# A change to a kernel

A Trainium2 kernel in raw Bass. Each change is traced through the code before it is run; then its result is given, and at the end why.

## The inputs

From the reference program:

~~~python
D_MODEL = 1024
BATCH = 1
SEQ = 1024
DEPTH = 1
DEC_BATCH = 8
DEC_SEQ = 1
PAST_LEN = 4096
PAGE_SIZE = 128
HEAD_DIM = 64
N_HEADS = D_MODEL // HEAD_DIM
MIX_WIDTH = N_HEADS * HEAD_DIM
NSA_HEADS = N_HEADS // 2
SB_HEADS = N_HEADS - NSA_HEADS
NSA_KV_HEADS = 2
NSA_GROUP = NSA_HEADS // NSA_KV_HEADS
CMP_BLOCK = 32
CMP_STRIDE = 16
CMP_HIDDEN = 2 * HEAD_DIM
SEL_BLOCK = 64
N_SEL = 16
N_LOCAL_FORCED = 2
WINDOW = 512
Q_BLOCK = 128
SEL_Q_BLOCK = 64
D_FF = ((8 * D_MODEL + 3 * 256 - 1) // (3 * 256)) * 256
ROPE_THETA = 10000.0
EPS = 1e-6
NEG = -1e30
Q_NSA_W = NSA_HEADS * HEAD_DIM
KV_NSA_W = 3 * 2 * NSA_KV_HEADS * HEAD_DIM
GATE_W = 3 * NSA_HEADS
SB_W = 3 * SB_HEADS * HEAD_DIM
OFF_KV = Q_NSA_W
OFF_GATE = OFF_KV + KV_NSA_W
OFF_SB = OFF_GATE + GATE_W
PROJ_W = OFF_SB + SB_W
kernel_name = 'hymba_nsa_stickbreaking_decode_step'
~~~

The reference program's inputs, by name, type and shape:

~~~text
x_prompt: float32 [1, 1024, 1024]
x_sample: float32 [8, 1, 1024]
cache_nsa_kv: float32 [1, 320, 128, 4, 2, 64]
cache_sb_kv: float32 [1, 320, 128, 2, 8, 64]
state_nsa_window: float32 [1, 8, 512, 2, 2, 64]
page_table: int32 [8, 32]
g_attn: float32 [1, 1024]
w_in: float32 [1, 1024, 2840]
g_q: float32 [1, 64]
g_k: float32 [1, 3, 64]
w_cmp1_k: float32 [1, 2048, 128]
w_cmp2_k: float32 [1, 128, 64]
pe_cmp_k: float32 [1, 32, 64]
w_cmp1_v: float32 [1, 2048, 128]
w_cmp2_v: float32 [1, 128, 64]
pe_cmp_v: float32 [1, 32, 64]
g_out_nsa: float32 [1, 8, 64]
g_out_sb: float32 [1, 8, 64]
w_out: float32 [1, 1024, 1024]
g_ffn: float32 [1, 1024]
w_gate_up: float32 [1, 1024, 5632]
w_down: float32 [1, 2816, 1024]
~~~

## The kernel

This version passes the check below. Parts that the changes do not touch are left out, as marked.

~~~python
import math
from contextlib import ExitStack
import numpy as np
import concourse.bass as bass
from concourse import mybir
F32 = mybir.dt.float32
F32R = mybir.dt.float32r
BF16 = mybir.dt.bfloat16
I32 = mybir.dt.int32
U32 = mybir.dt.uint32
ALU = mybir.AluOpType
ACT = mybir.ActivationFunctionType
AX = mybir.AxisListType
P = 128
D = 1024
SEQ = 1024
NB = 8
PAST = 4096
PAGE = 128
NPAGE = PAST // PAGE
# ... lines 21 to 27 left out
PROJ = 2840
KT = D // P
TILES = SEQ // P
NCP = (SEQ - 32) // 16 + 1
NCS = (PAST + 1 - 32) // 16 + 1
NBLK = PAST // 64
# ... lines 34 to 36 left out
SCALE = HD ** -0.5
COLS = [(0, 512), (512, 1024), (1024, 1304), (1304, 1816), (1816, 2328), (2328, 2840)]
GATE0, SBQ0, SBK0 = 1280, 1304, 1816
# ... lines 40 to 42 left out
def constants():
# ... lines 44 to 46 left out
    rot = np.stack([np.cos(ang), np.cos(ang), -np.sin(ang), np.sin(ang)], 1).astype(np.float32)
# ... lines 48 to 54 left out
    cmask = cmask.reshape(TILES, P, 64).transpose(1, 0, 2)
# ... lines 56 to 78 left out
    return {
        "c_rot": rot.reshape(TILES + 1, P, 128), "c_ident": np.eye(P, dtype=np.float32),
# ... lines 81 to 83 left out
def project(nc, io, g):
    with ExitStack() as ctx:
        sb = lambda n, s, t=F32: ctx.enter_context(nc.sbuf_tensor(n, s, t))
        ps = lambda n, s, t=F32: ctx.enter_context(nc.psum_tensor(n, s, t))
        sem = lambda n: g["sem"](n)
        KR, PR, NPG = 6, 4, NB * NPAGE
        g["z_s"] = io["h_s"][0:2 * P].rearrange("(p a) n -> p (a n)", p=P)
        w = sb("w_in_sb", [P, KT, PROJ])
        x = sb("x_sb", [P, 2, D])
        xT = sb("xT_sb", [P, 2, KT, P])
        pj = sb("proj_sb", [P, 2, PROJ])
        junk = sb("squares_sb", [P, D])
        ss = sb("ss_sb", [P, 2, 3])
        eps = sb("eps", [P, 1])
        graw = sb("gates_raw", [P, TILES + 1, 24])
        rot = sb("rot_sb", [P, TILES + 1, 2, HD])
        gat = sb("g_attn_col", [P, KT])
        gqk = sb("g_qk_sb", [P, 14, HD])
# ... lines 102 to 108 left out
        ts_hi = sb("turned_hi", [P, 14, P], F32R)
        ts_lo = sb("turned_lo", [P, 14, P], F32R)
        ts = sb("turned_sample", [P, 14, NB])
        zd = sb("z_all", [P, NB, NH, NPAGE])
# ... lines 113 to 118 stand in the diff
        pp = ps("pp", [P, 4, 512])
        pt = ps("pt", [P, 2, 512])
        w_loaded = [sem(f"w_loaded{c}") for c in range(6)]
        c_loaded, gat_loaded, table_loaded = sem("c_loaded"), sem("gat_loaded"), sem("table_loaded")
        x_loaded = [sem("x_loaded0"), sem("x_loaded1")]
        q_loaded = [sem("q_rows_loaded0"), sem("q_rows_loaded1")]
        k_loaded = [sem(f"key_page_loaded{r}") for r in range(KR)]
        x_rooted, x_rstd, x_turned, x_ready, eps_set = map(sem, ("x_rooted", "x_rstd", "x_turned", "x_ready", "eps_set"))
# ... lines 127 to 142 stand in the diff
                def load(n):
                    R, u = rows(n), n % 2
                    if n >= 2:
                        eng.wait_ge(x_rooted, n - 1)
                        eng.wait_ge(x_turned, 2 * (n - 1))
                    src = io["x_prompt"][0, (n - 1) * P:n * P, :] if n else io["x_sample"].rearrange("b t d -> (b t) d")
                    eng.dma_start(x[0:R, u, :], src).then_inc(x_loaded[u], 16)
                def key_page(m):
                    b, p = divmod(m, NPAGE)
                    if p == 0:
                        if b >= 2:
                            eng.wait_ge(multiplied, (b - 1) * NPAGE)
                        eng.dma_start(qb[:, b % 2], io["sbq_s"][b:b + 1, :].rearrange("o n -> (o n)").partition_broadcast(P)).then_inc(q_loaded[b % 2], 16)
                    if m >= KR:
# ... lines 157 to 187 stand in the diff
                eng.wait_ge(kv_stored, 32 * NTILE)
                eng.wait_ge(sb_stored, 16 * NTILE)
                eng.wait_ge(ts_stored, 32 * TILES)
                eng.wait_ge(sample_stored, 16)
            @block.gpsimd
            def _(eng):
                def multiply(m):
                    b, p = divmod(m, NPAGE)
                    if p == 0:
                        eng.wait_ge(q_loaded[b % 2], 16 * (b // 2) + 16)
                    eng.wait_ge(k_loaded[m % KR], 16 * (m // KR) + 16)
# ... lines 199 to 204 stand in the diff
            def _(eng):
                def square(n):
                    R, u = rows(n), n % 2
                    eng.wait_ge(x_loaded[u], 16 * (n // 2 + 1))
                    eng.drain()
                    eng.activation(junk[0:R, :], x[0:R, u, :], ACT.Square, accum_out=ss[0:R, u, 0:1])
                    if n == 0:
                        eng.wait_ge(eps_set, 1)
                    if n >= 2:
                        eng.wait_ge(x_rstd, n - 1)
                    eng.drain()
                    eng.activation(ss[0:R, u, 2:3], ss[0:R, u, 0:1], ACT.Sqrt, scale=1.0 / D, bias=eps[0:R, :]).then_inc(x_rooted, 1)
                def store_rows(n):
                    R, u, t0 = rows(n), n % 2, (n - 1) * P
                    k4 = kvo[0:R, 0:4, :].rearrange("p r e -> p (r e)")
                    k2 = kvo[0:R, 4:6, :].rearrange("p r e -> p (r e)")
                    eng.wait_ge(roped, n + 1)
                    if n >= 1:
                        eng.wait_ge(kv_stored, 32 * n)
                    rv = ro[0:R, 8:14, :].rearrange("p (r j) d -> p r (j d)", j=2)
                    kv = kvo[0:R, :, :].rearrange("p (r c) e -> p r c e", c=2)
                    pv = pj[0:R, u, 512:1280].rearrange("p (r c e) -> p r c e", r=3, c=2)
                    eng.activation(kv[:, :, 0, :], rv, ACT.Copy)
                    eng.activation(kv[:, :, 1, :], pv[:, :, 1, :], ACT.Copy).then_inc(kv_copied, 1)
# ... lines 229 to 235 stand in the diff
                    eng.wait_ge(turned_saved, 4 * n + 4)
                    if n == 0:
                        eng.dma_start(io["Ts"].rearrange("(m p) t -> p m t", p=P), ts[:, :, :], allow_slow_non_contiguous=True).then_inc(sample_stored, 16)
                        return
                    for name, part in (("T_hi", ts_hi), ("T_lo", ts_lo)):
                        eng.dma_start(io[name].rearrange("(m p) t -> p m t", p=P)[:, :, t0:t0 + P], part[:, :, :].bitcast(F32)).then_inc(ts_stored, 16)
                def round_turned(n, groups):
                    if n >= 2:
                        eng.wait_ge(ts_stored, 32 * (n - 1))
                    for b in groups:
                        eng.wait_ge(turned, 4 * n + b + 1)
                        for a, e, s in PARTS[b]:
# ... lines 248 to 276 stand in the diff
                    eng.activation(sq[0:R, 0:8, :].rearrange("p h d -> p (h d)"), pj[0:R, u, 0:512], ACT.Square)
# ... lines 278 to 287 stand in the diff
                eng.activation(g["gates"][0:NB, TILES, :], graw[0:NB, TILES, :], ACT.Sigmoid)
                store_turned(TILES)
            @block.tensor
            def _(eng):
                def x_transposes(n):
                    R, u = rows(n), n % 2
                    eng.wait_ge(x_loaded[u], 16 * (n // 2 + 1))
                    for b in range(2):
                        if n >= 1:
                            eng.wait_ge(x_ready, 2 * (n - 1) + b + 1)
                        for k in range(4):
                            mm = eng.transpose(px[:, b, k * P:k * P + R], x[0:R, u, (4 * b + k) * P:(4 * b + k + 1) * P], ident[0:R, 0:R])
                        mm.then_inc(x_turned, 1)
# ... lines 301 to 306 stand in the diff
                            eng.wait_ge(turned_saved, m - 1)
                        for k in range(4 * b, min(4 * b + 4, 14)):
                            if k < 4:
                                src = ro[0:R, 2 * k:2 * k + 2, :]
                            elif k < 6:
                                src = ro[0:R, 2 * k + 2:2 * k + 4, :]
                            else:
                                a = SBQ0 + (k - 6) * P
                                src = pj[0:R, u, a:a + P]
                            if k < 6:
# ... lines 317 to 342 stand in the diff
                def reduce(m):
                    b, p = divmod(m, NPAGE)
                    eng.wait_ge(multiplied, m + 1)
# ... lines 346 to 356 stand in the diff
                    eng.wait_ge(x_rooted, n + 1)
                    eng.reciprocal(ss[0:R, u, 1:2], ss[0:R, u, 2:3]).then_inc(x_rstd, 1)
                def rotate(n):
                    R, u = rows(n), n % 2
                    own = list(pages(n, 3))
                    eng.wait_ge(qk_squared, n + 1)
                    eng.tensor_reduce(hss[0:R, u, 0:14], sq[0:R, :, :], AX.X, ALU.add).then_inc(qk_summed, 1)
                    for m in own[0:2]:
# ... lines 365 to 371 stand in the diff
                    kk = pj[0:R, u, 512:1280].rearrange("p (r c j d) -> p r c j d", r=3, c=2, j=2)
                    eng.tensor_tensor(r1[0:R, 0:8, :], pj[0:R, u, 0:512].rearrange("p (h d) -> p h d", d=HD), rs[:, 0:8, :], ALU.mult)
                    eng.tensor_tensor(r1[0:R, 8:14, :].rearrange("p (r j) d -> p r j d", j=2), kk[:, :, 0, :, :], rs[:, 8:14, :].rearrange("p (r j) d -> p r j d", j=2), ALU.mult)
                    for m in own[2:4]:
                        reduce(m)
                    eng.drain()
                    if n == 0:
                        eng.wait_ge(c_loaded, 16 * 16)
                    eng.tensor_tensor(r1[0:R], r1[0:R], gqk[0:R], ALU.mult)
                    for m in own[4:6]:
                        reduce(m)
                    eng.drain()
                    cos, sin = (rot[0:R, n, i, :].unsqueeze(1).broadcast_to([R, 14, HD]) for i in range(2))
                    eng.tensor_tensor(ra[0:R], r1[0:R], cos, ALU.mult)
                    swapped = r1[0:R].rearrange("p h (s d) -> p h s d", s=2)[:, :, 1::-1, :]
                    eng.tensor_tensor(rb[0:R].rearrange("p h (s d) -> p h s d", s=2), swapped, sin.rearrange("p h (s d) -> p h s d", s=2), ALU.mult)
                    if n >= 1:
                        eng.wait_ge(turned, 4 * n)
                        eng.wait_ge(kv_copied, n)
                    for m in own[6:8]:
                        reduce(m)
                    eng.drain()
                    eng.tensor_tensor(ro[0:R], ra[0:R], rb[0:R], ALU.add).then_inc(roped, 1)
                def save_turned(n, groups):
                    R = rows(n)
                    if n >= 2:
                        eng.wait_ge(ts_stored, 32 * (n - 1))
                    for b in groups:
                        if n == 0:
                            eng.wait_ge(turned, b + 1)
                        else:
                            eng.wait_ge(rounded, 4 * (n - 1) + b + 1)
                        for a, e, s in PARTS[b]:
                            src = pt[:, b % 2, :].rearrange("p (k r) -> p k r", k=4)[:, a:e, 0:R]
                            out = slice(4 * b + a, 4 * b + e)
                            if n == 0:
                                ins = eng.tensor_scalar(ts[:, out, :], src, s, None, ALU.mult)
                                continue
                            ins = eng.scalar_tensor_tensor(ts_lo[:, out, :], src, s, ts_hi[:, out, :].bitcast(F32), ALU.mult, ALU.subtract)
# ... lines 411 to 431 stand in the diff
    hold = lambda n, s, t=F32: held.enter_context(nc.sbuf_tensor(n, s, t))
    g["kc"] = hold("kc_turned_d", [P, NB, NCS])
    g["vc"] = g["late"][:, 8192:10240].rearrange("p (c x d) -> p c x d", c=2, x=NB * KVH)
    mix_flat = g["mix"][:, :, :].rearrange("p t n -> p (t n)")
# ... lines 436 to 440 left out
    with ExitStack() as ctx:
        sb = lambda n, s, t=F32: ctx.enter_context(nc.sbuf_tensor(n, s, t))
        ps = lambda n, s, t=F32: ctx.enter_context(nc.psum_tensor(n, s, t))
        sem = lambda n: g["sem"](n)
        QUARTER, HALF, FIRST, BIAS = 8 * 256, 8, 127, 65
# ... lines 446 to 449 left out
        g.update({"masks": right("masks_b", [P, 3, P], BF16), "cmask": right("cmask_b", [P, TILES, 64], BF16),
# ... lines 451 to 461 left out
        px = ps("px_c", [P, 4, 512])
# ... lines 463 to 466 left out
        w_loaded = [sem("cmp_w_loaded_k"), sem("cmp_w_loaded_v")]
# ... lines 468 to 471 left out
        turned, hidden_done, gelu_done, block_done, keys_saved, values_saved = map(
            sem, ("rows_turned_s", "hidden_done", "gelu_done", "block_done", "keys_saved", "values_saved"))
        hi_saved, rest_saved, w_rounded, w_rest = map(sem, ("rows_hi_saved", "rows_rest_saved", "cmp_w_rounded", "cmp_w_rest"))
        pe_turned, cols_zeroed, pe_rounded, pe_rest, bias_saved = map(sem, ("pe_turned", "cols_zeroed", "pe_rounded", "pe_rest", "bias_saved"))
# ... lines 476 to 478 left out
        cmaskf = g["late"][:, 10624:11136].rearrange("p (t c) -> p t c", t=TILES)
        ready_for_decode, masks_loaded = sem("decode_tables_loaded"), sem("masks_loaded")
        def load_quarter(eng, who, b, h):
            for i in OWN[who]:
                page = eng.value_load(pt[0:1, bass.ds(b * NPAGE + 8 * h + i, 1)], min_val=0, max_val=NPOOL - 1)
                half = 64 * (i % 2)
                for r in range(2):
                    rows = io["cache_nsa"][bass.ds(page * 64, 64), r, 0:256].rearrange("s (v d) -> s v d", v=4)
                    eng.dma_start(pg[half:half + 64, h, i // 2, :, r, :], rows).then_inc(rows_loaded[who][h], 16)
        def load_pages(eng, who):
            def quarter(b, h):
                if not isinstance(b, int):
                    eng.wait_ge(turned, b * 16 + 4 * h - 8)
                elif h == 3:
# ... lines 493 to 501 left out
        width = lambda b, hf: BIAS + 1 if b is None else FIRST + 1
# ... lines 503 to 516 left out
        with nc.Block() as block:
# ... lines 518 to 526 left out
            def _(eng):
                for kk, s in enumerate("kv"):
                    eng.dma_start(pe[:, kk, :], io[f"pe_cmp_{s}"][0].rearrange("(m r) d -> m (r d)", r=2)).then_inc(pe_loaded, 16)
                for k in range(4):
                    for r in range(2):
                        rows = io["nsa_p"][2 * P * k:2 * P * (k + 1), 0:256].rearrange("(p r) (v d) -> r p v d", r=2, v=4)[r]
                        eng.dma_start(pg[:, 3, k, :, r, :], rows).then_inc(prompt_loaded, 16)
                eng.dma_start(pt[:, :], io["page_table"].rearrange("b (o n) -> o (b n)", o=1)).then_inc(table_ready, 16)
                for kk, s in enumerate("kv"):
                    eng.dma_start(w1[:, kk], io[f"w_cmp1_{s}"][0].rearrange("(a j p) n -> p a j n", a=2, p=P)).then_inc(w_loaded[kk], 16)
                for kk, s in enumerate("kv"):
# ... lines 538 to 545 left out
                for name, src in (("ovl", io["c_ov"]), ("selc", io["c_sel"]), ("ranks", io["c_ranks"]), ("blk", io["c_blk"]), ("pageof", io["c_pageof"]),
                                  ("own", io["c_own"]), ("pti", io["page_table"].rearrange("b n -> n b")), ("wn", io["win_new"])):
                    eng.dma_start(d[name][...], src, allow_slow_non_contiguous=True).then_inc(ready_for_decode, 16)
# ... lines 549 to 554 left out
            def _(eng):
# ... lines 556 to 559 left out
                def turn_tile(b, hf, t):
# ... lines 561 to 569 left out
                    for v in range(4):
                        src = pg[:, h, j, v, :, :].rearrange("p r d -> p (r d)")
                        mm = eng.transpose(px[:, t % 4, v * P:(v + 1) * P], src, ident[:, :])
# ... lines 573 to 629 left out
            def place(xt, b, hf, t):
                at = 16 * t + (hf if b is not None else 0)
                return xt[:, slot(b, hf), :, :, at:at + 16]
            turned_tile = lambda t: px[:, t % 4, :].rearrange("p (v c j) -> p v j c", v=4, j=8)
# ... lines 634 to 637 left out
            def _(eng):
# ... lines 639 to 641 left out
                zero(xt_hi[:, 1, :, :, FIRST + 1:FIRST + 2], 1)
                zero(xt_lo[:, 1, :, :, FIRST + 1:FIRST + 2], 1).then_inc(cols_zeroed, 1)
# ... lines 644 to 648 left out
                for kk in range(2):
                    ins = eng.tensor_tensor(pe_place(xt_lo, kk), pe_col(kk), pe_place(xt_hi, kk).bitcast(F32), ALU.subtract)
                ins.then_inc(pe_rest, 1)
# ... lines 652 to 654 left out
                def rest_of_tile(b, hf, t):
# ... lines 656 to 659 left out
                    if border:
                        eng.tensor_copy(xt_lo[:, 0, :, :, 0:1], xt_lo[:, 1, :, :, FIRST:FIRST + 1])
# ... lines 662 to 671 left out
                def save_values(b):
                    eng.wait_ge(block_done, 2 if b is None else b * 2 + 4)
                    if b is None:
                        src = pv[0:NCP, 0:256].rearrange("p (v c d) -> p v c d", v=2, c=2)[:, :, 0, :]
                        eng.tensor_copy(vcp[0:NCP, :, 0:HD], src).then_inc(values_saved, 1)
# ... lines 677 to 700 left out
            def _(eng):
                def round_w(i):
                    if i % 2 == 0:
                        eng.wait_ge(w_loaded[i // 2], 16)
                    eng.activation(w1_hi[:, i // 2, i % 2], w1[:, i // 2, i % 2], ACT.Copy).then_inc(w_rounded, 1)
                def round_tile(b, hf, t):
# ... lines 707 to 710 left out
                    if b is not None and t == 0:
                        if not (isinstance(b, int) and b == 0 and hf == 0):
                            eng.wait_ge(hidden_done, b * 4 + 2 * hf)
                        if border:
                            eng.activation(xt_hi[:, 0, :, :, 0:1], xt_hi[:, 1, :, :, FIRST:FIRST + 1].bitcast(F32), ACT.Copy)
                    eng.activation(place(xt_hi, b, hf, t), turned_tile(t), ACT.Copy).then_inc(hi_saved, 1)
                def gelu(b, hf, kk):
                    eng.wait_ge(hidden_done, kk + 1 if b is None else b * 4 + 2 * hf + kk + 3)
                    if b is None:
                        eng.wait_ge(bias_saved, kk + 1)
                        n, at, all_ = NCP, 0, NCP
                    else:
                        n, at, all_ = FIRST + hf, FIRST * hf, NCS
                        if hf == 0:
                            eng.wait_ge(block_done, b * 2 + 1 + kk)
                    src = ph[:, kk, 0:2 * width(b, hf)].rearrange("p (v c) -> p v c", v=2)[:, :, 0:n]
                    out = hid[:, kk, 0:2 * all_].rearrange("p (v c) -> p v c", v=2)[:, :, at:at + n]
                    eng.activation(out, src, ACT.Gelu_apprx_tanh, bias=peb[:, kk:kk + 1]).then_inc(gelu_done, 1)
# ... lines 729 to 737 left out
                def first():
# ... lines 739 to 743 left out
                    for kk in range(2):
                        ins = eng.activation(pe_place(xt_hi, kk), pe_col(kk), ACT.Copy)
                    ins.then_inc(pe_rounded, 1)
# ... lines 747 to 753 left out
def attend_prompt(nc, io, g):
    with ExitStack() as ctx:
        sb = lambda n, s, t=F32: ctx.enter_context(nc.sbuf_tensor(n, s, t))
        ps = lambda n, s, t=F32: ctx.enter_context(nc.psum_tensor(n, s, t))
        sem = g["sem"]
# ... lines 759 to 772 left out
        PT = ps("turned_ps", [P, 2, 512])
# ... lines 774 to 792 left out
        vx_loaded, dec_loaded, ones_set, pool_steps = map(sem, ("vx_loaded", "dec_consts_loaded", "ones_set", "pool_steps"))
# ... lines 794 to 798 left out
        qk_done, max_done, z_copied, log_done, relu_done, scan_done, logw_ready, exp_done, stick_done, turned, pv_done, out_done, steps = map(sem, names)
# ... lines 800 to 803 left out
        logged, sp_done, cum_done, logw_done, weights_done, v_used, masked, row_done, row_saved, row_stored = map(sem, names)
# ... lines 805 to 835 left out
        with nc.Block() as block:
# ... lines 837 to 895 left out
            def _(eng):
# ... lines 897 to 918 left out
                    edges = [((tiles - 1) * P, 1 if kind == "sb" else 0)]
# ... lines 920 to 933 left out
                def transposes(N, m):
                    u, t, kind, lo, tiles = BACK[m % U]
                    f = front_of(m)
                    src = prs if kind == "sb" else pr[:, f % 2]
# ... lines 938 to 950 left out
                def product(N, kv, m):
                    u, t, kind, lo, tiles = BACK[m % U]
                    base = (m // U) * G
                    for b in range(G0[m % U], G0[m % U + 1]):
                        eng.wait_ge(saved[b % 2], N * (G // 2) + (base + b) // 2 + 1)
                    if m % 4 == 0 and not (zero(N) and m == 0):
                        eng.wait_ge(out_done, N * (U // 4) + m // 4)
                    if zero(N) and m == 1:
                        eng.wait_ge(vx_loaded, 64)
                        eng.wait_ge(ones_set, 1)
                    if m % H == 3:
                        eng.wait_ge(values_loaded[u], (N if m >= 0 else N - 1) * 16 + 16)
                    for c in range(tiles):
                        if kind == "cmp":
                            l, r = prT[:, m % 2, 0, :], vcp[:, bass.ds(kv, 1), :].rearrange("p o d -> p (o d)")
                        elif kind == "sb":
                            l, r = prT[:, m % 2, c, :], vs[:, u, c, :]
                        else:
                            l, r = prT[:, m % 2, c, :], vx[:, 0 if kind == "sel" else 1, lo + c, bass.ds(kv, 1), :].rearrange("p o d -> p (o d)")
                        mm = eng.matmul(O[:, OUT[kind]:OUT[kind] + r.shape[-1]], l, r, start=c == 0, stop=c == tiles - 1)
                    mm.then_inc(pv_done, 1)
# ... lines 972 to 1012 left out
            def save_groups(eng, N, m, e):
                tiles = BACK[m % U][4]
                base, first = (m // U) * G, G0[m % U]
                for b in range(first, G0[m % U + 1]):
# ... lines 1017 to 1024 left out
                    src = PT[:, b % 2, 0:k * P].rearrange("p (c q) -> p c q", q=P)
                    if e == 0:
                        eng.tensor_copy(out, src).then_inc(saved[0], 1)
                    else:
                        eng.activation(out, src, ACT.Copy).then_inc(saved[1], 1)
            @block.scalar
            def _(eng):
# ... lines 1032 to 1065 left out
                def save_row(h):
                    eng.wait_ge(row_done, h + 1)
                    eng.wait_ge(row_stored, h * 16 + 16)
                    eng.activation(orow[:, :], DB[0:1, :], ACT.Copy).then_inc(row_saved, 1)
# ... lines 1070 to 1102 left out
            def _(eng):
# ... lines 1104 to 1119 left out
                def scan(N, s):
# ... lines 1121 to 1126 left out
                    eng.tensor_tensor_scan(rev(dd), rev(lg), rev(rl), 0.0, ALU.add, ALU.add).then_inc(scan_done, 1)
# ... lines 1128 to 1142 left out
                        eng.tensor_copy(mix[:, t:t + 4, bass.ds(h * HD + 512, HD)], raw[:, t:t + 4, OUT["sb"]:NOUT])
# ... lines 1144 to 1200 left out
def attend_new(nc, io, g):
    with ExitStack() as ctx:
        sb = lambda n, s, t=F32: ctx.enter_context(nc.sbuf_tensor(n, s, t))
        sem = lambda n: g["sem"](n)
        X, ROWS, NG = NB * KVH, 64, NSEL - 2
        HB, HALF = NB // 2, 32
# ... lines 1207 to 1224 left out
        R, Q1, Q2 = (late[:, a:a + 512].rearrange("p (x j) -> p x j", j=NBLK) for a in (10240, 10752, 2560))
# ... lines 1226 to 1235 left out
        ps = ctx.enter_context(nc.psum_tensor("dec_ps", [P, 8, 512], F32))
# ... lines 1237 to 1239 left out
        SC, PT, RB, ID = ps[0:ROWS, 0], ps[:, 1], ps[:, 2], ps[:, 3]
# ... lines 1241 to 1246 left out
        (q_spread, pt_set, cmp_scored, cmp_max, cmp_exped, cmp_probs, cmp_turned, cmp_saved, outer_done, base_done,
         rows_done, oh_done, ids_done, ids_set, k_turned, k_saved, new_turned, new_saved, win_scored, win_max, win_exped,
         win_turned, win_saved, sel_scored, sel_max, sel_exped, sel_turned, sel_saved, o_done, o_read, o_ready, o_stored, outs_stored) = map(sem, names)
# ... lines 1250 to 1256 left out
        def forced(eng, b):
            for half, n in ((0, 0), (1, NPAGE - 1)):
                page = eng.value_load(pt[0:1, b * NPAGE + n:b * NPAGE + n + 1], min_val=0, max_val=NPOOL - 1)
                src = cache[bass.ds(page, 1), 64 * half:64 * half + 64, 256:512].rearrange("o s e -> (o s) e")
                eng.dma_start(kv[64 * half:64 * half + 64, b, 0, :], src).then_inc(forced_loaded[b], 16)
        def gather(eng, e, bs):
# ... lines 1263 to 1265 left out
            for i, (b, j, z) in enumerate(todo):
# ... lines 1267 to 1269 left out
                src = io["cache_blocks"][bass.ds(here, 1)].rearrange("o s u d -> (o s) u d")[:, 4 + j:8:2, :]
                h, c = 64 * (z % 2), 1 + z // 2
                dst = kv[h:h + 64, b, c, :].rearrange("p (u j d) -> p u j d", u=2, j=2)[:, :, j, :]
                eng.dma_start(dst, src).then_inc(sel_loaded[b][e], 16)
        with nc.Block() as block:
            @block.sync
            def _(eng):
# ... lines 1277 to 1287 left out
                for i, (dst, src) in enumerate(((out_rows(0), o[:, 0, :]), (out_rows(2), o[:, 1, :]),
                                                (out_rows(1)[0:HALF], o_sel[:, 0, :]), (out_rows(1)[HALF:ROWS], o_sel[:, 1, :]))):
                    eng.wait_ge(o_ready, i + 1)
                    eng.dma_start(dst, src).then_inc(o_stored, 16)
# ... lines 1292 to 1434 left out
            def _(eng):
# ... lines 1436 to 1444 left out
                for j in range(KVH):
                    for b in range(NB):
                        ins = eng.tensor_copy(qb[64 * j:64 * j + 64, b, 8 * b + 4 * j:8 * b + 4 * j + 4], qT[64 * j:64 * j + 64, :, b])
                ins.then_inc(q_spread, 1)
# ... lines 1449 to 1467 left out
                for c in range(2):
                    ins = eng.tensor_tensor(outer[:, c], pS[:, c, :].unsqueeze(2).broadcast_to([P, X, NBLK]), ovl[:, c, :].unsqueeze(1).broadcast_to([P, X, NBLK]), ALU.mult)
                ins.then_inc(outer_done, 1)
# ... lines 1471 to 1494 left out
                def save_out(i, denominator):
# ... lines 1496 to 1498 left out
                    ins = eng.tensor_reduce(o[:, i, :], om.rearrange("p x d -> p d x"), AX.X, ALU.add)
                    if denominator is not None:
                        eng.reciprocal(st[:, denominator, 2:3], st[:, denominator, 1:2])
                        eng.drain()
                        ins = eng.tensor_scalar(o[:, i, :], o[:, i, :], st[:, denominator, 2:3], None, ALU.mult)
# ... lines 1504 to 1555 left out
def mix_out(nc, io, g):
    with ExitStack() as ctx:
        sb = lambda n, s, t=F32: ctx.enter_context(nc.sbuf_tensor(n, s, t))
        ps = lambda n, s, t=F32: ctx.enter_context(nc.psum_tensor(n, s, t))
        sem = lambda n: g["sem"](n)
        NTILE = TILES + 1
        rows = lambda n: P if n < TILES else NB
# ... lines 1563 to 1567 left out
        RAW = 2
# ... lines 1569 to 1577 left out
        ss = sb("h_ss", [P, 2, 3])
# ... lines 1579 to 1583 left out
        px = ps("px2", [P, 2, 512])
        py = ps("py2", [P, 2, 512])
        ph = ps("ph2", [P, 2, 2, 512])
        gout_loaded, gffn_loaded, dec_loaded, eps_set = map(sem, ("g_out_loaded", "g_ffn_loaded", "dec_loaded", "eps_set2"))
        w_loaded = [sem(f"w_out_loaded{r}") for r in range(RAW)]
# ... lines 1589 to 1593 left out
        mix_ready, squared, summed, rooted16, normed, turned, mT_saved, projected, h_done, h_rooted, h_normed, h_turned, h_saved = map(sem, names)
# ... lines 1595 to 1602 left out
                def load_w(k):
                    if k >= RAW:
                        eng.wait_ge(w_rest, k - RAW + 1)
                    eng.dma_start(raw[:, k % RAW], wv[:, k]).then_inc(w_loaded[k % RAW], 16)
# ... lines 1607 to 1797 left out
def swiglu(nc, io, g):
    NF, NC, CW, KH = DFF // P, 3, TOK // 3, KT // 2
    NTILE = TILES + 1
    rows = lambda n: P if n < TILES else NB
    with ExitStack() as ctx:
        sb = lambda n, s, t=F32: ctx.enter_context(nc.sbuf_tensor(n, s, t))
# ... lines 1804 to 1806 left out
        QW = D // 4
        wd_raw = late[:, 0:2 * NF * QW].rearrange("p (u f n) -> p u f n", u=2, f=NF)
        wd_loaded = [g["sem"](f"wd_loaded{q}") for q in range(4)]
        wdv = io["w_down"][0].rearrange("(f p) (q n) -> q p f n", p=P, q=4)
        with ExitStack() as c2:
            sem = lambda n: g["sem"](n)
# ... lines 1813 to 1819 left out
            pg = c2.enter_context(nc.psum_tensor("pg", [P, 2, NC, 512], F32))
# ... lines 1821 to 1916 left out
        with ExitStack() as c2:
            sem = lambda n: g["sem"](n)
            py = c2.enter_context(nc.psum_tensor("py3", [P, 4, 512], F32))
            HF = NF // 2
# ... lines 1921 to 1924 left out
            hr = c2.enter_context(nc.sbuf_tensor("h_back", [P, 4, QW], F32))
# ... lines 1926 to 1931 left out
            CG = 4
# ... lines 1933 to 2031 left out
def build(nc, io):
    with ExitStack() as ctx:
        sb = lambda n, s, t=F32: ctx.enter_context(nc.sbuf_tensor(n, s, t))
        taken = []
        def new_sem(name):
            taken.append(nc.alloc_semaphore(name))
# ... lines 2038 to 2043 left out
        g = {"sem": new_sem, "ident": sb("ident", [P, P]), "gates": sb("gates", [P, TILES + 1, 24])}
# ... lines 2045 to 2071 left out
    arrays, io = {}, {}
# ... lines 2073 to 2077 left out
        io[name] = nc.dram_tensor("in_" + name, a.shape, mybir.dt.from_np(a.dtype), kind="ExternalInput").ap()
    for name, a in constants().items():
        arrays[name] = np.ascontiguousarray(a)
        io[name] = nc.dram_tensor(name, a.shape, F32, kind="ExternalInput").ap()
# ... lines 2082 to 2084 left out
        io[n] = flat(outs[n])
# ... lines 2086 to 2093 left out
        io[part] = scratch(part, (NT * HD, SEQ))
# ... lines 2095 to 2109 left out
~~~

## The check

Each version is built for the chip and then run in the instruction-level simulator with its race detector on. The run must end, and the outputs must be finite and agree with the reference within bounds. A version can fail by a data race, a semaphore race, a deadlock, NaN or inf, wrong values, a read of memory that it has not written, or a refusal by the build. The simulator fills memory that was never written with NaN and refuses most reads of bytes that still belong to an earlier tile.

## Change 1, to the kernel above

~~~diff
--- before.py
+++ after.py
@@ -113,6 +113,7 @@
         kr = sb("key_pages", [P, KR, 512])
         prod = sb("key_products", [P, PR, 512])
         qb = sb("sb_q_rows", [P, 2, 512])
+        xTs = sb("x_sample_turned", [P, KT, NB])
         sbq = qb[0:NB, 1, :]
         table = sb("page_row", [1, NPG], I32)
         px = ps("px", [P, 2, 512])
@@ -127,16 +128,18 @@
         proj_done, proj_saved = map(sem, ("proj_done", "proj_saved"))
         qk_squared, qk_summed, qk_rooted, roped, kv_copied = map(sem, ("qk_squared", "qk_summed", "qk_rooted", "roped", "kv_copied"))
         turned, turned_saved, sbq_scaled, sbq_stored = map(sem, ("turned", "turned_saved", "sbq_scaled", "sbq_stored"))
-        multiplied, reduced, rounded = map(sem, ("keys_multiplied", "keys_reduced", "turned_rounded"))
+        multiplied, reduced, rounded, summed = map(sem, ("keys_multiplied", "keys_reduced", "turned_rounded", "sample_summed"))
         PARTS = ([(0, 4, SCALE)], [(0, 2, 1.0), (2, 4, SCALE)], [(0, 2, SCALE), (2, 4, 1.0)], [(0, 2, 1.0)])
         kv_stored, sb_stored, ts_stored, sample_stored, z_stored = map(sem, ("kv_stored", "sb_stored", "ts_stored", "sample_stored", "z_stored"))
         NTILE = TILES + 1
         COLS = [(SBQ0, SBK0), (0, 512), (512, 1024), (1024, 1304), (1816, 2328), (2328, 2840)]
         rows = lambda n: P if n else NB
         ident = g["ident"]
-        PAGES = [(0, 0, 0, 8)] + [(8, 7, 8, 8)] * TILES
-        FIRST = [[sum(map(sum, PAGES[:n])) + sum(PAGES[n][:k]) for k in range(5)] for n in range(NTILE)]
+        PAGES = [(4, 6, 6, 8, 2), (0, 4, 4, 8, 0), (0, 0, 0, 8, 6)] + [(6, 6, 6, 8, 6)] * (TILES - 3)
+        PAGES.append((8, 7, 8, 8, NPG - sum(map(sum, PAGES)) - 31))
+        FIRST = [[sum(map(sum, PAGES[:n])) + sum(PAGES[n][:k]) for k in range(6)] for n in range(NTILE)]
         pages = lambda n, k: range(FIRST[n][k], FIRST[n][k + 1])
+        at = lambda n, c: 2 * c + n if n < 2 else 6 * n + c
         with nc.Block() as block:
             @block.sync
             def _(eng):
@@ -157,31 +160,26 @@
                         eng.wait_ge(multiplied, m - KR + 1)
                     page = eng.value_load(table[0:1, m:m + 1], min_val=0, max_val=NPOOL - 1)
                     eng.dma_start(kr[:, m % KR], io["cache_sb"][bass.ds(page * P, P), 0, :]).then_inc(k_loaded[m % KR], 16)
+                def load_w(c):
+                    a, b = COLS[c]
+                    eng.dma_start(w[:, :, a:b], wv[:, :, a:b]).then_inc(w_loaded[c], 16)
                 load(0)
                 eng.dma_start(gat[:, :], io["g_attn"].rearrange("a (k p) -> p (a k)", p=P), allow_slow_non_contiguous=True).then_inc(gat_loaded, 16)
                 wv = io["w_in"][0].rearrange("(k p) n -> p k n", p=P)
-                for c, (a, b) in enumerate(COLS):
-                    eng.dma_start(w[:, :, a:b], wv[:, :, a:b]).then_inc(w_loaded[c], 16)
-                    if c == 2:
-                        load(1)
+                load_w(0)
+                load(1)
                 eng.dma_start(table[:, :], io["page_table"].rearrange("b (o n) -> o (b n)", o=1)).then_inc(table_loaded, 16)
-                for h in range(8):
-                    eng.dma_start(gqk[:, h, :], io["g_q"][0].partition_broadcast(P)).then_inc(c_loaded, 16)
-                for r in range(3):
-                    for j in range(2):
-                        eng.dma_start(gqk[:, 8 + 2 * r + j, :], io["g_k"][0, r].partition_broadcast(P)).then_inc(c_loaded, 16)
-                eng.dma_start(rot[:, 0], io["c_rot"][TILES].rearrange("p (a e) -> p a e", a=2)).then_inc(c_loaded, 16)
-                eng.dma_start(rot[:, 1:NTILE], io["c_rot"][0:TILES].rearrange("n p (a e) -> p n a e", a=2)).then_inc(c_loaded, 16)
+                load_w(1)
+                load_w(2)
                 eng.wait_ge(table_loaded, 16)
                 eng.wait_ge(sbq_stored, 16)
-                for n in range(NTILE):
-                    for m in pages(n, 0):
-                        key_page(m)
-                    if n + 2 < NTILE:
-                        load(n + 2)
-                    for k in (1, 2, 3):
-                        for m in pages(n, k):
-                            key_page(m)
+                for m in range(NPG):
+                    key_page(m)
+                    if m in (2, 5, 8):
+                        load_w(m // 3 + 3)
+                    for n in range(2, NTILE):
+                        if m == (10 if n == 2 else FIRST[n - 1][1]):
+                            load(n)
                 eng.wait_ge(reduced, NPG)
                 eng.dma_start(g["z_s"], zd[:, :, :, :].rearrange("p b h n -> p (b h n)")).then_inc(z_stored, 16)
                 eng.wait_ge(z_stored, 16)
@@ -199,6 +197,13 @@
                     if m >= PR:
                         eng.wait_ge(reduced, m - PR + 1)
                     eng.tensor_tensor(prod[:, m % PR], kr[:, m % KR], qb[:, b % 2], ALU.mult).then_inc(multiplied, 1)
+                for h in range(8):
+                    eng.dma_start(gqk[:, h, :], io["g_q"][0].partition_broadcast(P)).then_inc(c_loaded, 16)
+                for r in range(3):
+                    for j in range(2):
+                        eng.dma_start(gqk[:, 8 + 2 * r + j, :], io["g_k"][0, r].partition_broadcast(P)).then_inc(c_loaded, 16)
+                eng.dma_start(rot[:, 0], io["c_rot"][TILES].rearrange("p (a e) -> p a e", a=2)).then_inc(c_loaded, 16)
+                eng.dma_start(rot[:, 1:NTILE], io["c_rot"][0:TILES].rearrange("n p (a e) -> p n a e", a=2)).then_inc(c_loaded, 16)
                 for m in range(NPG):
                     multiply(m)
             @block.scalar
@@ -229,7 +234,7 @@
                     eng.wait_ge(kv_copied, n + 1)
                     eng.dma_start(io["nsa_p"][t0:t0 + R, :] if n else io["nsa_s"], k4).then_inc(kv_stored, 16)
                     eng.dma_start(io["win_p"][t0:t0 + R, :] if n else io["win_new"], k2).then_inc(kv_stored, 16)
-                    eng.wait_ge(proj_saved, 6 * n + 6)
+                    eng.wait_ge(proj_saved, at(n, 5) + 1)
                     eng.dma_start(io["sb_p"][t0:t0 + R, :] if n else io["sb_s"], pj[0:R, u, SBK0:PROJ]).then_inc(sb_stored, 16)
                 def store_turned(n):
                     t0 = (n - 1) * P
@@ -248,29 +253,28 @@
                             src = pt[:, b % 2, :].rearrange("p (k r) -> p k r", k=4)[:, a:e, :]
                             ins = eng.activation(ts_hi[:, 4 * b + a:4 * b + e, :], src, ACT.Copy, scale=s)
                         ins.then_inc(rounded, 1)
-                square(0)
-                for n in range(NTILE):
-                    R, u = rows(n), n % 2
-                    if n + 1 < NTILE:
-                        square(n + 1)
-                    for c, (a, b) in enumerate(COLS):
-                        if n >= 2 and c == 0:
+                def save(n, c):
+                    R, u, (a, b) = rows(n), n % 2, COLS[c]
+                    if c == 0:
+                        if n >= 2:
                             eng.wait_ge(sb_stored, 16 * (n - 1))
                             eng.wait_ge(turned, 4 * (n - 1))
                             eng.wait_ge(roped, n - 1)
-                        if c == 0:
-                            eng.wait_ge(x_rstd, n + 1)
-                        eng.wait_ge(proj_done, 6 * n + c + 1)
-                        eng.activation(pj[0:R, u, a:b], pp[0:R, (6 * n + c) % 4, 0:b - a], ACT.Copy, scale=ss[0:R, u, 1:2]).then_inc(proj_saved, 1)
-                        if n == 0 and c == 0:
-                            eng.drain()
-                            eng.activation(sbq, pj[0:R, u, SBQ0:SBK0], ACT.Copy, scale=SCALE).then_inc(sbq_scaled, 1)
-                            eng.wait_ge(sbq_scaled, 1)
-                            eng.dma_start(io["sbq_s"], sbq).then_inc(sbq_stored, 16)
-                        if n >= 2 and c in (3, 4):
-                            round_turned(n - 1, (0, 1) if c == 3 else (2, 3))
-                        if n >= 1 and c == 3:
-                            store_rows(n - 1)
+                        eng.wait_ge(x_rstd, n + 1)
+                    if n == 0:
+                        eng.wait_ge(summed, c + 1)
+                        src = pj[0:R, u, a:b]
+                    else:
+                        eng.wait_ge(proj_done, at(n, c) + 1)
+                        src = pp[0:R, at(n, c) % 4, 0:b - a]
+                    eng.activation(pj[0:R, u, a:b], src, ACT.Copy, scale=ss[0:R, u, 1:2]).then_inc(proj_saved, 1)
+                    if n == 0 and c == 0:
+                        eng.drain()
+                        eng.activation(sbq, pj[0:R, u, SBQ0:SBK0], ACT.Copy, scale=SCALE).then_inc(sbq_scaled, 1)
+                        eng.wait_ge(sbq_scaled, 1)
+                        eng.dma_start(io["sbq_s"], sbq).then_inc(sbq_stored, 16)
+                def square_heads(n):
+                    R, u = rows(n), n % 2
                     eng.drain()
                     if n >= 1:
                         eng.wait_ge(roped, n)
@@ -278,10 +282,46 @@
                     kk = pj[0:R, u, 512:1280].rearrange("p (r c e) -> p r c e", r=3, c=2)[:, :, 0, :]
                     eng.activation(sq[0:R, 8:14, :].rearrange("p (r j) d -> p r (j d)", j=2), kk, ACT.Square).then_inc(qk_squared, 1)
                     eng.activation(graw[0:R, (n - 1) % NTILE, :], pj[0:R, u, GATE0:GATE0 + 24], ACT.Copy)
+                def root_heads(n):
+                    R, u = rows(n), n % 2
                     eng.wait_ge(qk_summed, n + 1)
                     eng.activation(hss[0:R, u, 0:14], hss[0:R, u, 0:14], ACT.Sqrt, scale=1.0 / HD, bias=eps[0:R, :]).then_inc(qk_rooted, 1)
-                    if n >= 1:
-                        store_turned(n - 1)
+                square(0)
+                save(0, 0)
+                square(1)
+                save(1, 0)
+                for c in range(1, 6):
+                    save(0, c)
+                    save(1, c)
+                    if c == 3:
+                        square_heads(0)
+                        root_heads(0)
+                square(2)
+                square_heads(1)
+                root_heads(1)
+                for n in range(2, NTILE):
+                    if n + 1 < NTILE:
+                        square(n + 1)
+                    for c in range(6):
+                        save(n, c)
+                        if n == 2:
+                            if c == 0:
+                                store_rows(0)
+                                store_turned(0)
+                            if c in (2, 3):
+                                round_turned(1, (0, 1) if c == 2 else (2, 3))
+                            if c == 4:
+                                store_rows(1)
+                        else:
+                            if c in (1, 2):
+                                round_turned(n - 1, (0, 1) if c == 1 else (2, 3))
+                            if c == 4:
+                                store_rows(n - 1)
+                        if c == 3:
+                            square_heads(n)
+                            root_heads(n)
+                        if c == 5:
+                            store_turned(n - 1)
                 round_turned(TILES, range(4))
                 store_rows(TILES)
                 eng.activation(g["gates"][:, 0:TILES, :], graw[:, 0:TILES, :], ACT.Sigmoid)
@@ -301,6 +341,7 @@
                 def head_transposes(n, groups):
                     R, u = rows(n), n % 2
                     eng.wait_ge(roped, n + 1)
+                    eng.wait_ge(proj_saved, at(n, 4) + 1)
                     for b in groups:
                         m = 4 * n + b
                         if m >= 2:
@@ -317,26 +358,41 @@
                                 src = src.rearrange("p h d -> p (h d)")
                             mm = eng.transpose(pt[:, m % 2, (k % 4) * P:(k % 4) * P + R], src, ident[0:R, 0:R])
                         mm.then_inc(turned, 1)
-                for n in range(NTILE):
-                    R, u = rows(n), n % 2
-                    x_transposes(n) if n == 0 else None
-                    for c, (a, b) in enumerate(COLS):
-                        m = 6 * n + c
-                        if c == 0:
-                            eng.wait_ge(x_ready, 2 * n + 2)
+                def product(n, c):
+                    R, u, (a, b), m = rows(n), n % 2, COLS[c], at(n, c)
+                    if c == 0:
+                        eng.wait_ge(x_ready, 2 * n + 2)
+                    if n == 0:
+                        eng.wait_ge(w_loaded[c], 16)
+                    if m >= 4:
+                        eng.wait_ge(proj_saved, m - 3)
+                    for k in range(KT):
+                        if n == 0:
+                            r0 = 32 * (k % 4)
+                            mm = eng.matmul(pp[r0:r0 + NB, m % 4, 0:b - a], xTs[:, k, :], w[:, k, a:b], start=k < 4, stop=k >= 4)
+                        else:
+                            mm = eng.matmul(pp[0:R, m % 4, 0:b - a], xT[:, u, k, 0:R], w[:, k, a:b], start=(k == 0), stop=(k == KT - 1))
+                    mm.then_inc(proj_done, 1)
+                x_transposes(0)
+                for c in range(6):
+                    product(0, c)
+                    if c == 0:
+                        x_transposes(1)
+                    if c == 5:
+                        x_transposes(2)
+                    product(1, c)
+                for n in range(2, NTILE):
+                    for c in range(6):
+                        if n == 2:
+                            if c == 0:
+                                head_transposes(0, range(4))
+                            if c in (2, 3):
+                                head_transposes(1, (0, 1) if c == 2 else (2, 3))
+                        elif c in (1, 2):
+                            head_transposes(n - 1, (0, 1) if c == 1 else (2, 3))
                         if c == 4 and n + 1 < NTILE:
                             x_transposes(n + 1)
-                        if c == 4 and n >= 1:
-                            head_transposes(n - 1, (0, 1))
-                        if c == 5 and n >= 1:
-                            head_transposes(n - 1, (2, 3))
-                        if n == 0:
-                            eng.wait_ge(w_loaded[c], 16)
-                        if m >= 4:
-                            eng.wait_ge(proj_saved, m - 3)
-                        for k in range(KT):
-                            mm = eng.matmul(pp[0:R, m % 4, 0:b - a], xT[:, u, k, 0:R], w[:, k, a:b], start=(k == 0), stop=(k == KT - 1))
-                        mm.then_inc(proj_done, 1)
+                        product(n, c)
                 head_transposes(TILES, range(4))
             @block.vector
             def _(eng):
@@ -346,11 +402,12 @@
                     eng.tensor_reduce(zd[:, b, :, NPAGE - 1 - p], prod[:, m % PR].rearrange("p (h d) -> p h d", h=NH), AX.X, ALU.add).then_inc(reduced, 1)
                 def save_xT(n):
                     R, u = rows(n), n % 2
-                    if n >= 2:
+                    if n >= 3:
                         eng.wait_ge(proj_done, 6 * (n - 1))
                     for b in range(2):
                         eng.wait_ge(x_turned, 2 * n + b + 1)
-                        eng.tensor_tensor(xT[:, u, 4 * b:4 * b + 4, 0:R], px[:, b, :].rearrange("p (k r) -> p k r", k=4)[:, :, 0:R],
+                        out = xT[:, u, 4 * b:4 * b + 4, :] if n else xTs[:, 4 * b:4 * b + 4, :]
+                        eng.tensor_tensor(out, px[:, b, :].rearrange("p (k r) -> p k r", k=4)[:, :, 0:R],
                                           gat[:, 4 * b:4 * b + 4].to_broadcast([P, 4, R]), ALU.mult).then_inc(x_ready, 1)
                 def row_rstd(n):
                     R, u = rows(n), n % 2
@@ -365,7 +422,7 @@
                         reduce(m)
                     eng.wait_ge(qk_rooted, n + 1)
                     eng.reciprocal(hss[0:R, u, 0:14], hss[0:R, u, 0:14])
-                    if n + 1 < NTILE:
+                    if 1 <= n < TILES:
                         row_rstd(n + 1)
                     eng.drain()
                     rs = hss[0:R, u, 0:14].to_broadcast([R, 14, HD])
@@ -411,21 +468,53 @@
                         ins.then_inc(turned_saved, 1)
                 eng.memset(eps[:, :], EPS).then_inc(eps_set, 1)
                 eng.wait_ge(gat_loaded, 16)
+                def reduce_all(n, k):
+                    for m in pages(n, k):
+                        reduce(m)
+                def sum_sample(c):
+                    (a, b), bank = COLS[c], at(0, c) % 4
+                    out = pj[0:NB, 0, a:b]
+                    eng.wait_ge(proj_done, at(0, c) + 1)
+                    eng.tensor_copy(out, pp[0:NB, bank, 0:b - a])
+                    for r in range(1, 4):
+                        eng.drain()
+                        ins = eng.tensor_tensor(out, pp[32 * r:32 * r + NB, bank, 0:b - a], out, ALU.add)
+                    ins.then_inc(summed, 1)
                 save_xT(0)
                 row_rstd(0)
-                for n in range(NTILE):
-                    for k in (0, 1):
-                        for m in pages(n, k):
-                            reduce(m)
+                sum_sample(0)
+                save_xT(1)
+                row_rstd(1)
+                sum_sample(1)
+                reduce_all(0, 0)
+                sum_sample(2)
+                reduce_all(0, 1)
+                sum_sample(3)
+                reduce_all(0, 2)
+                sum_sample(4)
+                rotate(0)
+                sum_sample(5)
+                save_xT(2)
+                reduce_all(0, 4)
+                save_turned(0, range(4))
+                rotate(1)
+                save_turned(1, (0, 1))
+                reduce_all(1, 1)
+                save_turned(1, (2, 3))
+                reduce_all(1, 2)
+                save_xT(3)
+                rotate(2)
+                reduce_all(2, 4)
+                for n in range(3, NTILE):
+                    reduce_all(n, 0)
+                    save_turned(n - 1, (0, 1))
+                    reduce_all(n, 1)
+                    save_turned(n - 1, (2, 3))
+                    reduce_all(n, 2)
                     if n + 1 < NTILE:
                         save_xT(n + 1)
-                    if n >= 1:
-                        save_turned(n - 1, (0, 1))
-                    for m in pages(n, 2):
-                        reduce(m)
-                    if n >= 1:
-                        save_turned(n - 1, (2, 3))
                     rotate(n)
+                    reduce_all(n, 4)
                 save_turned(TILES, range(4))
 def compress(nc, io, g):
     held = g["held"] = ExitStack()
~~~

### Trace

1. The diff in order.
 - Adds SBUF `xTs` [128, 8, 8] F32.
 - Adds semaphore `summed`.
 - Replaces `PAGES` by five-entry tuples and extends `FIRST`; adds `at(n, c)`.
 - Sync: `load_w`, one loop over 256 pages, weight loads after pages 2, 5 and 8, x loads at chosen pages.
 - GpSimd: takes over the 16 `c_loaded` DMAs ahead of its multiplies.
 - Scalar: `save`, `square_heads`, `root_heads`, tiles 0 and 1 interleaved; the `store_rows` wait becomes `at(n, 5) + 1`.
 - Tensor: extra `proj_saved` wait in `head_transposes`; `product` puts tile 0 in four quadrants of a `pp` bank; new order.
 - Vector: `save_xT` writes `xTs` for tile 0; `row_rstd` is called for tiles 0 and 1 explicitly; `sum_sample`; new order of reductions.

2. `xTs` costs 8*8*4 = 256 bytes a partition, small growth. `save_xT(0)` writes all of it in two halves, each with `x_ready`, and `product(0, 0)` waits for `x_ready` 2. Its bytes are written before the first read.

3. Numbering. `at` gives 0, 2, 4, 6, 8, 10 for tile 0, then 1, 3, ..., 11 for tile 1, then 12 upward. Tensor issues (0,0), (1,0), (0,1), ..., (1,5), and scalar saves in the same order. `eng.wait_ge(proj_saved, m - 3)` at m = 4 wants save 0, the last user of bank 0. At m = 11 it wants 8 saves, which covers m = 7. For tile 0 the bank's reader is vector, but the save waits for `summed`, so the bank is covered.

4. Do the four partial sums of tile 0 disturb one another? Outputs start at partitions 0, 32, 64, 96, with `start=k < 4`. The Trainium skill page on PSUM says that the first matmul's flag clears bits over the bank on the written quadrants only, so k = 0..3 clear four separate quadrants and k = 4..7 add. All contract over 128 rows, so no different row tiles are involved. M = 8 keeps each inside one quadrant.

5. `sum_sample` copies rows 0..7, then adds rows 32r..32r+7 from PSUM to `pj` in SBUF, with a `drain` before each add. Each add has one PSUM input and one SBUF input, so neither the single-PSUM-input rule nor the two-SBUF-quadrant hang applies. The last add increments `summed`, and scalar waits for `c + 1` before scaling in place. Sound.

6. Constants: 8 + 6 + 2 = 16 DMAs from GpSimd, against `eng.wait_ge(c_loaded, 16 * 16)`. They precede `multiply(0)` and wait for nothing. Closed.

7. Page numbers. The first three sums are 26, 16 and 14; five tiles of 32 follow, so 216; the last tuple ends with 256 - 216 - 31 = 9, giving 256. Totals agree.
 - FIRST[0] = [0, 4, 10, 16, 24, 26].
 - FIRST[1] = [26, 26, 30, 34, 42, 42].
 - FIRST[2] = [42, 42, 42, 42, 50, 56].
 - FIRST[3] = [56, 62, 68, 74, 82, 88].

8. Sync progress. `key_page(m)` for m >= 6 waits for `multiplied` m - 5. Weight load 5 follows page 8, which needs 3 multiplies, available without any reduction. `load(2)` follows page 10, which needs `multiplied` 5, and multiply 4 needs `reduced` 1. `reduce_all(0, 0)` supplies that after `sum_sample(1)`, whose weights are already issued. No cycle here.

9. Vector through tile 0. It reduces 0..3, 4..9 and 10..15, then sums c = 4. `product(0, 4)` has m = 8 and needs five saves, reachable. `rotate(0)` waits for `qk_squared`; scalar runs `square_heads(0)` after `save(1, 3)`, m = 7. That needs no later vector work. `rotate(0)` reduces pages 16..23. After `sum_sample(5)` and `save_xT(2)`, `reduce_all(0, 4)` reduces 24 and 25. The count of `reduced` is now exactly 26.

10. Is `save_turned(0, range(4))` reachable? Tensor has finished tile 1's products and runs `head_transposes(0, range(4))` first in tile 2, with `roped` 1 and nine saves present. `turned` climbs as banks are freed by `turned_saved`. Vector passes on to `rotate(1)`. There `qk_squared` 2 comes from `square_heads(1)`, after `save(1, 5)` and `square(2)`, all reachable; `load(2)` was issued in step 8.

11. Which pages does `rotate(1)` reduce? `own = list(pages(n, 3))` gives 34..41. The printed vector order is:
 `rotate(1)`, `save_turned(1, (0, 1))`, `reduce_all(1, 1)`, `save_turned(1, (2, 3))`, `reduce_all(1, 2)`.
 `pages(1, 1)` is 26..29 and `pages(1, 2)` is 30..33. Both stand after `rotate(1)`, so 34 is asked for before 26. Can the rings carry that skip?

12. `reduce(34)` executes `eng.wait_ge(multiplied, m + 1)`, i.e. 35. GpSimd multiplies strictly from 0 to 255, and before multiply m it runs `eng.wait_ge(reduced, m - PR + 1)` with PR = 4. Multiply 29 needs `reduced` 26, which holds. Multiply 30 needs `reduced` 27, which does not hold. So `multiplied` stops at 30. Vector wants 35 and will raise `reduced` no further until it gets there.

13. Could other lines reduce 26..33 earlier? `reduced` is incremented only in `reduce`, on vector. The calls before `rotate(1)` are `reduce_all(0, ...)` for k = 0, 1, 2, 4 and `rotate(0)`, 26 in all. The loop `for m in own[0:2]` in `rotate` stands right after the head sum, with own[0] = 34. Sync cannot help either: page 36 waits for `multiplied` 31. Vector and GpSimd hold each other on every schedule.

14. Tiles 3 to 8 call k = 0, 1, 2, then rotate (3), then 4, in ascending order, and tile 2 has zero pages before its k = 3. Only tile 1 has its groups in a different order from the tuple.

15. Earlier hazards, briefly. `save_xT(2)` writes `xT` slot 0 without a `proj_done` wait, but tile 0 used `xTs`, so that slot has no reader yet. `row_rstd(2)` waits for `x_rooted` 3, raised after tile 0's saves on scalar's strict FIFO with a drain before it. Neither gives a race before the stop.

16. Forecast: the certain fault met first is the cycle at `rotate(1)`: vector waiting for `multiplied` 35, GpSimd for `reduced` 27, with values 30 and 26. A hang is expected.

Verdict before the run: it deadlocks (chance of passing: 3 in 100).

### Result

The version deadlocked.

~~~text
DeadlockException: Deadlock detected!
simulate(): machine quiescent with 10 timeline(s) still parked — deadlock:
  Core 0: PL waits for DVE, DVE waits for PL.
  The program has branches, so an instruction said to be still to come may never run.
  Core 0: PL is stuck at I-4576 (TensorTensor, kernel.py:199): keys_reduced (Sem137) is 26 and must be >= 27. DVE I-6655 (TensorReduce, kernel.py:402) would add 1, but DVE is stuck at it; 229 more instructions would add to it.
  Core 0: DVE is stuck at I-6655 (TensorReduce, kernel.py:402): keys_multiplied (Sem136) is 30 and must be >= 35. PL I-4576 (TensorTensor, kernel.py:199) would add 1, but PL is stuck at it; 225 more instructions would add to it.
  Core 0: SP is stuck at I-694 (TensorLoad, kernel.py:161): keys_multiplied (Sem136) is 30 and must be >= 31. PL I-4576 (TensorTensor, kernel.py:199) would add 1, but PL is stuck at it; 225 more instructions would add to it.
  Core 0: ACT is stuck at I-5322 (Drain, just before kernel.py:215): x_loaded1 (Sem111) is 16 and must be >= 32. SP I-813 (DMACopy, kernel.py:152) would add 16, but comes 36 instructions after I-694, where SP is stuck; 2 more instructions would add to it.
  Core 0: P
~~~

## Trying a fix

Steps 11 to 13 found it: `keys_reduced` 26 of 27 parks PL, `keys_multiplied` 30 of 35 parks DVE. Tile 1's middle groups must become tile 2's. A self-wait hides behind it: `save(2, 0)` needs `sb_stored` 16, which only the later `store_rows(0)` starts.

~~~diff
--- before.py
+++ after.py
@@ -136,5 +136,5 @@
         rows = lambda n: P if n else NB
         ident = g["ident"]
-        PAGES = [(4, 6, 6, 8, 2), (0, 4, 4, 8, 0), (0, 0, 0, 8, 6)] + [(6, 6, 6, 8, 6)] * (TILES - 3)
+        PAGES = [(4, 6, 6, 8, 2), (0, 0, 0, 8, 0), (0, 4, 4, 8, 6)] + [(6, 6, 6, 8, 6)] * (TILES - 3)
         PAGES.append((8, 7, 8, 8, NPG - sum(map(sum, PAGES)) - 31))
         FIRST = [[sum(map(sum, PAGES[:n])) + sum(PAGES[n][:k]) for k in range(6)] for n in range(NTILE)]
@@ -300,4 +300,6 @@
                 square_heads(1)
                 root_heads(1)
+                store_rows(0)
+                store_turned(0)
                 for n in range(2, NTILE):
                     if n + 1 < NTILE:
@@ -306,7 +308,4 @@
                         save(n, c)
                         if n == 2:
-                            if c == 0:
-                                store_rows(0)
-                                store_turned(0)
                             if c in (2, 3):
                                 round_turned(1, (0, 1) if c == 2 else (2, 3))
@@ -500,7 +499,7 @@
                 rotate(1)
                 save_turned(1, (0, 1))
-                reduce_all(1, 1)
+                reduce_all(2, 1)
                 save_turned(1, (2, 3))
-                reduce_all(1, 2)
+                reduce_all(2, 2)
                 save_xT(3)
                 rotate(2)
~~~

Vector now reduces 26..33 in `rotate(1)`, then 34..37, 38..41 and 42..49; the total stays 256. `load(3)` moves from page 42 to 34, where `multiplied` 29 is reachable. `store_rows(0)` and `store_turned(0)` need only `roped` 1, 11 saves and `turned_saved` 4, all present once `rotate(1)` has begun, and they supply `kv_copied` 1 and `sb_stored` 16. A race or value fault in the later tiles, never yet run, is the remaining risk. Chance of passing: 85 in 100.

The patched version passed the check.

The run confirms both repairs together: the pages ascend, tile 2 starts, and the check ends clean; neither repair was tested alone, and the patched version was not run on a chip. It cures the fault. The "must" in the cause is false: both reductions could also have gone ahead of `rotate(1)`. The patch gives up issuing `square(3)` and `save(2, 0)` ahead of tile 0's two store calls.

## Why change 1 failed

The rule comes from the code: GpSimd multiplies in page order over PR = 4 product slots, so it can lead the reductions by at most four, and vector has to reduce pages in ascending order. Before the change each tile called its groups in the order of its tuple, with `rotate` last.

The second fault, which the printed message does not show and which is read from the code, has its own rule: a wait on a strict FIFO engine is hopeless when its only increment is started later on that engine. Before the change `store_rows(n - 1)` stood at c = 3 of tile n, so tile 0's store was issued in tile 1, ahead of `save(2, 0)`. The change put it behind that save. The same call raises the `kv_copied` 1 that `rotate(1)` needs, so moving it after `root_heads(1)` serves both waits.

A chip would hang too: the waits are unsatisfiable on every schedule, which the Trainium skill page on debugging hangs names as a usual cause.

The trace in hindsight. Steps 11 to 13 decided it and hold: they took the skip in the page order through to both blocked waits and to sync's, and the message bears them out. The result also settles that the run reaches `rotate(1)`. The trace never tested scalar's order in tile 2, so it missed the wait in `save(2, 0)` for a store issued afterwards on the same engine. The patched version does not have it. These steps rested on printed lines.

To carry over. When a consumer's work on a ring is regrouped by a table, write out the item numbers in the order the calls take them and check that they ascend, since a skip over as many items as the ring holds, or more, hangs both sides, and a shorter skip can let the count free a slot that is still to be read. When calls on one engine are reordered, check for each wait that its only increment does not come later on that same engine.
